# A change to a kernel

A Trainium2 kernel in Tile. Each change is traced through the code before it is run; then its result is given, and at the end why.

## The inputs

From the reference program:

~~~python
D_MODEL = 1024
BATCH = 1
SEQ = 1024
DEPTH = 2
BLOCK = 128
A_HEADS = 8
A_HEAD_DIM = 64
A_WIDTH = A_HEADS * A_HEAD_DIM
DILATED = ((128, 1), (512, 4), (2048, 16))
B_WIDTH = D_MODEL - A_WIDTH
SCONV_WIDTH = 3
IN_SPLITS = (A_WIDTH, A_WIDTH, A_WIDTH, B_WIDTH, B_WIDTH, B_WIDTH)
IN_WIDTH = sum(IN_SPLITS)
RET_HEADS = 4
RET_KDIM = D_MODEL // RET_HEADS
RET_VDIM = 2 * D_MODEL // RET_HEADS
RET_CHUNK = 128
ROPE_BASE = 10000.0
D_FF = 2816
FFN_CONV_WIDTH = 3
EPS = 1e-6
N_EVEN = (DEPTH + 1) // 2
N_ODD = DEPTH // 2
kernel_name = "hybrid_dilated_shortconv_retention_trunk"
_drawn_inputs = setup_inputs
def setup_inputs(seed: int = 0) -> dict:
    key = jax.random.key(seed)
    ks = jax.random.split(key, 24)
    nrm = lambda k, shape, s: jax.random.normal(k, shape, jnp.float32) * s
    gain = lambda k, shape: 1.0 + 0.02 * jax.random.normal(k, shape, jnp.float32)
    D = D_MODEL
    return {
        "x": jax.random.normal(ks[0], (BATCH, SEQ, D), jnp.float32),
        "even_norm": gain(ks[1], (N_EVEN, D)),
        "even_w_in": nrm(ks[2], (N_EVEN, D, IN_WIDTH), D ** -0.5),
        "even_q_gain": gain(ks[3], (N_EVEN, A_HEAD_DIM)),
        "even_k_gain": gain(ks[4], (N_EVEN, A_HEAD_DIM)),
        "even_sconv_w": nrm(ks[5], (N_EVEN, SCONV_WIDTH, B_WIDTH), SCONV_WIDTH ** -0.5),
        "even_w_out": nrm(ks[6], (N_EVEN, A_WIDTH + B_WIDTH, D), (A_WIDTH + B_WIDTH) ** -0.5),
        "odd_norm": gain(ks[7], (N_ODD, D)),
        "ret_wq": nrm(ks[8], (N_ODD, D, RET_HEADS * RET_KDIM), D ** -0.5),
        "ret_wk": nrm(ks[9], (N_ODD, D, RET_HEADS * RET_KDIM), D ** -0.5),
        "ret_wv": nrm(ks[10], (N_ODD, D, RET_HEADS * RET_VDIM), D ** -0.5),
        "ret_wg": nrm(ks[11], (N_ODD, D, RET_HEADS * RET_VDIM), D ** -0.5),
        "ret_gn_gain": gain(ks[12], (N_ODD, RET_HEADS, RET_VDIM)),
        "ret_wo": nrm(ks[13], (N_ODD, RET_HEADS * RET_VDIM, D), (RET_HEADS * RET_VDIM) ** -0.5),
        "ffn_norm": gain(ks[14], (DEPTH, D)),
        "ffn_w_up": nrm(ks[15], (DEPTH, D, 2 * D_FF), D ** -0.5),
        "ffn_conv_w": nrm(ks[16], (DEPTH, FFN_CONV_WIDTH, 2 * D_FF), FFN_CONV_WIDTH ** -0.5),
        "ffn_w_down": nrm(ks[17], (DEPTH, D_FF, D), D_FF ** -0.5),
    }
def setup_inputs(seed=0):
    import zlib
    import numpy as np
    out = dict(_drawn_inputs(seed))
    spreads = {}
    factors = {'even_q_gain': 8.0,
     'even_k_gain': 8.0,
     'odd_norm': 3.258,
     'ret_gn_gain': 6.847,
     'ffn_norm': 2.822}
    for name, (base, spread) in spreads.items():
        noise = np.random.default_rng([zlib.crc32(name.encode()), seed]).standard_normal(out[name].shape)
        drawn = base * np.exp(spread * noise) if base else spread * noise
        out[name] = __import__('jax').numpy.asarray(drawn.astype(out[name].dtype))
    for name, factor in factors.items():
        out[name] = (out[name] * factor).astype(out[name].dtype)
    return out
~~~

## The kernel

This version passes the check below. Parts that the changes do not touch are left out, as marked.

~~~python
from itertools import chain
import numpy as np
import concourse.bass as bass
import concourse.tile as tile
from concourse import mybir
F32 = mybir.dt.float32
F32R = mybir.dt.float32r
AF = mybir.ActivationFunctionType
ALU = mybir.AluOpType
P = 128
T = 1024
D = 1024
NT = T // P
KT = D // P
HALF = 512
DFF = 2816
NFF = DFF // P
AH = 8
EPS = 1e-6
RAW = 3
HL = 6
FILL = 3
PLAN = "s0 q0 s1 q1 r0 t0 s2 q2 c0 r1 t1 s3 q3 c1 r2 t2 c2 r3 h3 t3 c3 h4"
PLAN_LATE = "t0 c0 s2 q2 t1 s3 q3 c1 r2 t2 c2 r3 t3 h3 c3 h4"
SFILL = ((1, 1, 2), (1, 0, 2))
OFILL = ((0, 1, 1, 0), (1, 1, 1, 0))
MIX = (0, 0, 0, 0, 3, 3, 2)
LAST_MIX = (0, 0, 0, 0, 3, 0, 0)
PAIRS = ((0, 2), (1, 3), (4, 6), (5, 7))
ORDER = tuple(t for p in PAIRS for t in p)
PASSES = ((0, 0), (0, 1), (1, 0))
def _constants():
    ident = np.eye(P, dtype=np.float32)
    delta = np.arange(P)[:, None] - (np.arange(T)[None, :] - (T - P))
    count = np.zeros((P, T), np.int64)
    for window, dil in ((128, 1), (512, 4), (2048, 16)):
        count += (delta >= 0) & (delta % dil == 0) & (delta // dil <= window // dil)
    mask = np.where(count > 0, np.log(np.maximum(count, 1)), -1e30).astype(np.float32)
    tri = np.ones((P, HALF), np.float32)
    tri[:, :P] = np.triu(np.ones((P, P), np.float32))
    half = 128
    inv = np.float32(10000.0) ** (-np.arange(half, dtype=np.float32) / np.float32(half))
    ang = (np.arange(T, dtype=np.float32)[:, None] * inv[None, :]).astype(np.float32).astype(np.float64)
    cos, sin = np.cos(ang).T, np.sin(ang).T
    rot = np.zeros((4, 2, P, 4, HALF), np.float32)
    t = np.arange(T, dtype=np.float64)
    for h in range(4):
        lg = np.log1p(-(2.0 ** (-5.0 - h)))
        dq, dk = np.exp(lg * (t - HALF)), np.exp(lg * (HALF - t)) / 16.0
        for i, tab in enumerate((cos * dq, sin * dq, cos * dk, sin * dk)):
            for s in range(2):
                rot[h, s, :, i, :] = tab[:, s * HALF : (s + 1) * HALF]
    return {"c_ident": ident, "c_mask": mask, "c_tri": tri, "c_rot": rot}
def trunk(tc, a):
    nc = tc.nc
    act, dve, pool, pe, sync = nc.scalar, nc.vector, nc.gpsimd, nc.tensor, nc.sync
    PSUM = bass.MemoryType.PSUM
    uid = [0]
    def nm(s):
        uid[0] += 1
        return f"{s}_{uid[0]}"
    class Pool:
        def __init__(self, name, side="left", space=None):
            kw = {} if space is None else {"space": space}
            self.cm = tc.tile_pool(name=nm(name), bufs=1, side=side, **kw)
            self.p = self.cm.__enter__()
        def tile(self, shape, tag, bufs=1, dt=F32):
            return self.p.tile(shape, dt, tag=tag, name=nm(tag), bufs=bufs)
        def close(self):
            self.cm.__exit__(None, None, None)
    def psum_pool(name):
        return Pool(name, space=PSUM)
    def f(ap):
        return ap.bitcast(F32)
    def split(hi, lo, src, eng=None):
        act.copy(hi, src)
        (eng or pool).tensor_tensor(lo, src, f(hi), ALU.subtract)
    cp = Pool("cp")
    wp = Pool("wp")
    xp = Pool("xp")
    sm = Pool("sm")
    ident = cp.tile([P, P], "ident")
    mhalf = cp.tile([P, 8], "mhalf")
    cols = cp.tile([P, 30], "cols")
    qgain = cp.tile([P, 1], "qgain")
    xb = xp.tile([P, NT, D], "xb")
    def load(src, n=512):
        raw = wp.tile([P, 512], "raw", RAW)
        sync.dma_start(out=raw if n == 512 else raw.rearrange("p (a n) -> p a n", n=n), in_=src)
        return raw
    def hilo(src, into=None, eng=None):
        hl = wp.tile([P, 2, 512], "hl", HL, F32R) if into is None else into
        split(hl[:, 0, :], hl[:, 1, :], src, eng)
        return hl
    def col_block(w, c0, half):
        return load(w[half * 512 : (half + 1) * 512, c0 : c0 + P].rearrange("(a p) n -> p a n", p=P), P)
    def row_block(w, r, c0):
        return load(w[r * P : (r + 1) * P, c0 : c0 + 512])
    def w_cols(w, c0):
        b = [hilo(col_block(w, c0, i)) for i in range(2)]
        return lambda s, k: b[k // 4][:, s, (k % 4) * P : (k % 4 + 1) * P]
    def w_rows(w, r):
        return [hilo(row_block(w, r, hf * 512)) for hf in range(2)]
    def rsqrt_mean(out, ss, n, width):
        pool.tensor_scalar(out, ss, 1.0 / n, EPS, ALU.mult, ALU.add)
        pool.tensor_tensor(out, out, mhalf[:, :width], ALU.pow)
    def row_gains(g, parts):
        for i, t in enumerate(parts):
            sync.dma_start(out=t, in_=g[0:1, i * HALF : (i + 1) * HALF].to_broadcast([P, HALF]))
        return parts
    def inverse_rms(xt, junk):
        ss = sm.tile([P, 1], "ss", 4)
        act.activation(junk, xt, AF.Square, accum_out=ss)
        r = sm.tile([P, 1], "rr", 8)
        rsqrt_mean(r, ss, D, 1)
        return r
    def normed(xt, r, g, xn):
        for i in range(2):
            cs = slice(i * HALF, (i + 1) * HALF)
            dve.scalar_tensor_tensor(xn[:, cs], xt[:, cs], r, g[i], ALU.mult, ALU.mult)
        return xn
    def turn(xn, h, bank):
        pt = bank()
        for k in range(4):
            pe.transpose(pt[:, k * P : (k + 1) * P], xn[:, (4 * h + k) * P : (4 * h + k + 1) * P], ident)
        return pt.rearrange("p (k t) -> p k t", k=4)
    def combine(n, pts, xc, t12, t34):
        ts = slice(n * P, (n + 1) * P)
        b11, b12, b21, b22 = pts
        t1, t2, t3, t4 = (
            t[:, i * HALF : (i + 1) * HALF].rearrange("p (k t) -> p k t", k=4) for t in (t12, t34) for i in range(2)
        )
        def put(b, src, eng):
            split(xc[b][:, 0, :, ts], xc[b][:, 1, :, ts], src, eng)
        act.copy(t4, b12)
        dve.tensor_tensor(t1, t4, b11, ALU.subtract)
        put(0, b11, dve)
        dve.tensor_tensor(t3, b22, t4, ALU.subtract)
        dve.tensor_tensor(t2, b22, t1, ALU.subtract)
        put(2, b22, dve)
        dve.tensor_tensor(t4, t2, b21, ALU.subtract)
        put(1, b21, dve)
        for b, t in ((3, t1), (5, t3), (4, t2), (6, t4)):
            put(b, t, pool)
    def strassen(w, c1, c2, xc, fp, banks, out, spare=None):
        np_ = len(banks)
        width = HALF // np_
        helper = pool if np_ == 1 else dve
        def product(u, hl, b, first=True):
            for k in range(4):
                for i, (ws, xs) in enumerate(PASSES):
                    pe.matmul(
                        u, hl[:, ws, k * P : (k + 1) * P], xc[b][:, xs, k, cols_],
                        start=(first and k == 0 and i == 0), stop=(k == 3 and i == 2), skip_group_check=True,
                    )
        def half(u, i):
            return u.rearrange("p (a b t) -> p a b t", a=2, b=2)[:, ps_ : ps_ + 2 // np_, i, :]
        def v(u):
            return u.rearrange("p (a t) -> p a t", t=256)
        def s_tile():
            return fp.tile([P, 512], "s", 3)
        hl = {}
        def weights(name, src, into=None):
            if name not in hl:
                hl[name] = hilo(src, into, helper)
        for n, bank in enumerate(banks):
            cols_, ps_ = slice(n * width, (n + 1) * width), n
            if n == 0:
                a11 = col_block(w, c1, 0)
                weights(11, a11)
                a21, a22 = col_block(w, c2, 0), col_block(w, c2, 1)
                s1, s2, s3 = s_tile(), s_tile(), s_tile()
                dve.tensor_tensor(s1, a21, a22, ALU.add)
                dve.tensor_tensor(s2, s1, a11, ALU.subtract)
                helper.tensor_tensor(s3, a11, a21, ALU.subtract)
                a12 = col_block(w, c1, 1)
                weights(12, a12)
                u1, u2 = fp.tile([P, T], "u", 4), fp.tile([P, T], "u", 4)
            x, y, wb, z = (bank()[:, :width] for _ in range(4))
            product(x, hl[11], 0)
            act.copy(half(u1, 0), v(x))
            if n == 0:
                weights(22, a22)
            yield
            product(y, hl[12], 1)
            dve.tensor_tensor(half(u1, 0), half(u1, 0), v(y), ALU.add)
            if n == 0:
                weights("s2", s2)
            yield
            product(wb, hl[22], 6)
            if n == 0:
                weights("s1", s1)
                s4 = s_tile()
                helper.tensor_tensor(s4, a12, s2, ALU.subtract)
            yield
            product(x, hl["s2"], 4, False)
            act.copy(half(u1, 1), v(x))
            if n == 0:
                weights("s3", s3)
            yield
            product(z, hl["s1"], 3)
            act.copy(half(u2, 1), v(z))
            if n == 0:
                weights("s4", s4, spare() if spare else None)
            yield
            product(x, hl["s3"], 5, False)
            dve.tensor_tensor(half(u2, 1), half(u2, 1), v(x), ALU.add)
            act.copy(half(u2, 0), v(x))
            dve.tensor_tensor(half(u2, 0), half(u2, 0), v(wb), ALU.subtract)
            yield
            product(z, hl["s4"], 2, False)
            dve.tensor_tensor(half(u1, 1), half(u1, 1), v(z), ALU.add)
            if n == np_ - 1:
                out += [u1, u2]
            yield
    def sweep(lhs, ws, tiles, bank, after=None):
        n = len(ws)
        for t in tiles:
            for hf in range(2):
                o = bank()
                for j in range(n):
                    for i, (ls, w) in enumerate(PASSES):
                        pe.matmul(
                            o, lhs[j](ls, t), ws[j][hf][:, w, :],
                            start=(j == 0 and i == 0), stop=(j == n - 1 and i == 2),
                        )
                xs = xb[:, t, hf * 512 : (hf + 1) * 512]
                dve.tensor_tensor(xs, xs, o, ALU.add)
            if after:
                after(t)
            yield
    def run(gen):
        for _ in gen:
            pass
    xtp = Pool("xtp")
    xT = xtp.tile([P, 2, KT, T], "xT", dt=F32R)
    vp = Pool("vp")
    vf = vp.tile([P, NT, HALF], "vf")
    np_ = Pool("nrm", "right")
    w_in = a["even_w_in"][0]
    def load_x(t):
        sync.dma_start(out=xb[:, t, :], in_=a["x"][0, t * P : (t + 1) * P, :])
    load_x(0)
    sync.dma_start(out=ident, in_=a["c_ident"])
    g0 = row_gains(a["even_norm"][0:1], [np_.tile([P, HALF], f"g{i}") for i in range(2)])
    load_x(1)
    r0 = np_.tile([P, P], "r0")
# ... lines 248 to 259 left out
    def sconv(k, j):
        return cols[:, 4 * k + j : 4 * k + j + 1]
    def gncol(h, j):
        return cols[:, 12 + 4 * h + j : 13 + 4 * h + j]
    ps = psum_pool("ps1")
    def n_bank():
        return ps.tile([P, 512], "n", 4)
    def n_rows(t):
        xn = np_.tile([P, D], "xn", 2)
        return normed(xb[:, t, :], inverse_rms(xb[:, t, :], xn), g0, xn)
    xn = n_rows(0)
    for t in range(NT):
        pts = [turn(xn, h, n_bank) for h in range(2)]
# ... lines 273 to 282 left out
    dve.tensor_scalar(qgain, cols[:, 28:29], cols[:, 29:30], 0.125, ALU.mult, ALU.mult)
    def natural(w, c0, half, banks):
        for k in range(KT):
            hl = early.pop(0) if early else hilo(row_block(w, k, c0))
            for t in range(4):
                t0 = (half * 4 + t) * P
                for i, (xs, ws) in enumerate(PASSES):
                    pe.matmul(
                        banks[t], xT[:, xs, k, t0 : t0 + P], hl[:, ws, :],
                        start=(k == 0 and i == 0), stop=(k == KT - 1 and i == 2),
                    )
    flip = [0]
    def four_banks():
        flip[0] ^= 1
        return [ps.tile([P, 512], "nu"[flip[0]], 4) for _ in range(4)]
    xq = xb.rearrange("p (c two) d -> p c two d", two=2)
    for isk in (1, 0):
        for half in range(2):
            banks = four_banks()
            natural(w_in, 512 * isk, half, banks)
            for t in range(4):
                tt = half * 4 + t
                sq = np_.tile([P, 512], "sq", 2)
                act.activation(sq, banks[t], AF.Square)
                ss = np_.tile([P, AH], "ss8", 4)
                dve.tensor_reduce(ss, sq.rearrange("p (h d) -> p h d", h=AH), mybir.AxisListType.X, ALU.add)
                r = np_.tile([P, AH], "rr8", 4)
# ... lines 310 to 317 left out
        banks = four_banks()
# ... lines 319 to 325 left out
    msk = tp.tile([P, T], "msk")
    sync.dma_start(out=msk, in_=a["c_mask"])
    def halves(w, c0):
        hl = w_cols(w, c0)
        for hf in range(2):
            u = ps.tile([P, 512], "u", 2)
            for k in range(KT):
                for i, (ws, xs) in enumerate(PASSES):
                    pe.matmul(
                        u, hl(ws, k), xT[:, xs, k, hf * 512 : (hf + 1) * 512],
                        start=(k == 0 and i == 0), stop=(k == KT - 1 and i == 2),
                    )
                yield None
            yield slice(hf * 512, (hf + 1) * 512), u
    def gated_conv(c):
        z = tp.tile([P, T], "z")
# ... lines 342 to 357 left out
    def softmax(qk, head, qb):
        h0 = head * 64
        probs = []
        for i in (2 * qb, 2 * qb + 1):
            nk = (i + 1) * P
            pr_ = tp.tile([P, T], "p", 4)
            mx = None
            for k0 in range(0, nk, 512):
                n = min(512, nk - k0)
                sp = ps.tile([P, 512], "s", 3)
# ... lines 368 to 372 left out
                m2 = tp.tile([P, 1], "mx", 8)
# ... lines 374 to 378 left out
            ng = tp.tile([P, 1], "ng", 4)
            dve.tensor_scalar(ng, mx, -1.0, None, ALU.mult)
            dn = tp.tile([P, 1], "dn", 4)
            act.activation(pr_[:, :nk], pr_[:, :nk], AF.Exp, bias=ng, accum_out=dn)
            rd = tp.tile([P, 1], "rd", 4)
# ... lines 384 to 387 left out
    def weigh(probs, vh, st, head, qb, fill):
        h0 = head * 64
        pv = ps.tile([P, 256], "pv")
        def product(ph, blocks):
            for kb, col, n in blocks:
                for s in range(2):
                    pe.matmul(
                        pv[:, 256 - n :], vh[:, kb, head].rearrange("p s d -> p (s d)"),
                        ph[:, s, col : col + n], start=(kb == 0 and s == 0), stop=(kb == 2 * qb + 1 and s == 1),
                    )
        held = None
        for kg in range(qb + 1):
            pt = ps.tile([P, 512], "pt", 2)
# ... lines 401 to 407 left out
            ph = tp.tile([P, 2, 512], "ph", 2, dt=F32R)
# ... lines 409 to 416 left out
        tmp = tp.tile([64, 256], "pvt", 2)
        act.copy(tmp, pv[64:128, :])
        dve.tensor_tensor(st[h0 : h0 + 64, qb * 256 : (qb + 1) * 256], pv[0:64, :], tmp, ALU.add)
    def heads(pr, fill):
        qk = tp.tile([P, 2, 2, T], "qk", dt=F32R)
        for half in range(2):
            for s in (1, 0):
                pt = ps.tile([P, 512], "pt", 2)
# ... lines 425 to 436 left out
    def values(pr):
        vh = tp.tile([P, NT, 2, 2, 64], "vh", dt=F32R)
        vs = vf[:, :, pr * P : (pr + 1) * P].rearrange("p t (h d) -> p t h d", h=2)
        act.copy(vh[:, :, :, 0, :], vs)
        dve.tensor_tensor(vh[:, :, :, 1, :], vs, f(vh[:, :, :, 0, :]), ALU.subtract)
        return vh
    w_out = a["even_w_out"][0]
    mix = {}
    def gather(js, into, src=None):
        for j in js:
            hl = into.tile([P, 2, T], "h" if j == 6 else f"ab{j}", dt=F32R)
            split(hl[:, 0, :], hl[:, 1, :], xb[:, j, :] if src is None else src, dve if j in (1, 5, 0, 6) else None)
            mix[j] = hl
            if src is None:
                load_x(j)
    def project(js, tiles, bank, after=None):
        return sweep(
            [lambda s, t, h=mix[j]: h[:, s, t * P : (t + 1) * P] for j in js],
            [w_rows(w_out, (j // 2) + (4 if j % 2 else 0)) for j in js], tiles, bank, after,
        )
    def u_bank():
        return ps.tile([P, 512], "u", 2)
# ... lines 459 to 473 left out
    steps = filler()
    def fill(n):
        for _ in range(n):
            next(steps, None)
    units = [(pr, qb, head) for pr in range(4) for qb in range(4) for head in range(2)]
    st3 = tp.tile([P, T], "st3")
    at = {"heads": 1, "values": 1, "pairs": 0}
    qk, vh = heads(0, lambda n: None), values(0)
    held = softmax(qk, 0, 0)
    for n, (pr, qb, head) in enumerate(units):
        probs = held
        if n + 1 < len(units):
            pr2, qb2, head2 = units[n + 1]
            if pr2 != pr:
                qk = heads(pr2, fill)
                at["heads"] += 1
                if pr2 == 3:
                    load_x(6)
            held = softmax(qk, head2, qb2)
        fill(FILL)
        weigh(probs, vh, st3 if pr == 3 else xb[:, 2 * pr, :], head, qb, fill)
        if n + 1 < len(units) and pr2 != pr:
            vh = values(pr2)
            at["values"] += 1
            at["pairs"] += 1
    run(steps)
    mp = mix["mp"]
    gather((6,), mp, st3)
    tp.close()
    ps.close()
    ps = psum_pool("ps3")
    def o_bank():
        return ps.tile([P, 512], "o", 4)
    def b_bank():
        return ps.tile([P, 512], "b", 4)
    for js in ((0, 2), (4,)):
        run(project(js, ORDER, o_bank))
    mix["ab"].close()
    wk = Pool("wk")
    xcp = {}
    def open_xc():
        for b in (2, 5, 3, 4, 6, 1, 0):
            xcp[b] = Pool("xc", "right")
    def close_xc(*parts):
        for b in parts:
            xcp[b].close()
    def xc_tiles():
        return [xcp[b].tile([P, 2, 4, HALF], "xc", dt=F32R) for b in range(7)]
    open_xc()
    def u_tile():
        return mp.tile([P, T], "u", 4)
    def h_tile():
        return mp.tile([P, 2, T], "h", dt=F32R)
    class Norming:
        def __init__(self, g):
            self.g = row_gains(g, [wk.tile([P, HALF], "s", 3) for _ in range(2)])
            self.r, self.rows, self.pts = {}, {}, {}
        def play(self, plan, xc=None, sweep=None, head=None):
            for what, n in plan.split():
                n = int(n)
                if what in "sh":
                    for _ in range(2 if what == "s" else n):
                        next(sweep if what == "s" else head)
                elif what == "q":
                    self.r[n] = [
                        inverse_rms(xb[:, t, :], wk.tile([P, T], "s", 3, mybir.dt.bfloat16)) for t in PAIRS[n]
                    ]
                elif what == "r":
                    self.rows[n] = [normed(xb[:, t, :], r, self.g, u_tile()) for t, r in zip(PAIRS[n], self.r[n])]
                elif what == "t":
                    self.pts[n] = [turn(xn, h, b_bank) for h in range(2) for xn in self.rows[n]]
                else:
                    combine(n, self.pts[n], xc, u_tile(), u_tile())
    def first_block(w, c1, c2, xc):
        us = []
        def spare():
            return h_tile().rearrange("p s (a n) -> p (s a) n", a=2)[:, :2, :]
        return strassen(w, c1, c2, xc, Both, (o_bank, b_bank), us, spare), us
    class Both:
        @staticmethod
        def tile(shape, tag, bufs):
            return (mp if tag == "u" else wk).tile(shape, tag, bufs)
    xc = xc_tiles()
    nrm = Norming(a["ffn_norm"][0:1])
    head = first_block(a["ffn_w_up"][0], 0, NFF * P, xc)
    nrm.play(PLAN, xc, project((6,), ORDER, o_bank), head[0])
    def ffn(l, xc, head, tail):
        w_up, w_down = a["ffn_w_up"][l], a["ffn_w_down"][l]
        cc = wk.tile([P, 132], "cc")
        cw = a["ffn_conv_w"][l].rearrange("k (j c) -> k j c", c=P)
        def conv_columns():
            rows = u_tile()
            sync.dma_start(out=rows[:88, :P], in_=cw[0:2].rearrange("k j c -> (k j) c"))
            sync.dma_start(out=rows[:44, P : 2 * P], in_=cw[2])
            pc = o_bank()
            pe.transpose(pc[:, :88], rows[:88, :P], ident[:88, :88])
            pe.transpose(pc[:, 88:132], rows[:44, P : 2 * P], ident[:44, :44])
            dve.tensor_copy(cc, pc[:, :132])
        def wcol(k, j):
            return cc[:, 44 * k + j : 44 * k + j + 1]
        def conv(j, us, ranges):
            cs = u_tile(), u_tile()
            if len(ranges) == 1:
                h = h_tile()
                h = [h[:, :, :HALF], h[:, :, HALF:]]
            else:
                h = [wp.tile([P, 2, HALF], "hl", HL, F32R) for _ in ranges]
            for t0, t1 in ranges:
                for jj, u, c in ((NFF + j, us[1], cs[1]), (j, us[0], cs[0])):
                    act.mul(c[:, t0:t1], u[:, t0:t1], wcol(2, jj))
                    for d in (1, 2):
                        s0 = max(t0, d)
                        dve.scalar_tensor_tensor(
                            c[:, s0:t1], u[:, s0 - d : t1 - d], wcol(2 - d, jj), c[:, s0:t1], ALU.mult, ALU.add
                        )
                c = cs[0][:, t0:t1]
                act.activation(c, c, AF.Silu)
                dve.tensor_tensor(c, c, cs[1][:, t0:t1], ALU.mult)
                for i in range(t0, t1, HALF):
                    split(h[i // HALF][:, 0], h[i // HALF][:, 1], cs[0][:, i : i + HALF])
            return h
        def down(j, h, tiles, after=None):
            def lhs(s, t):
                return h[t // 4][:, s, t % 4 * P : (t % 4 + 1) * P]
            return sweep([lhs], [w_rows(w_down, j)], tiles, o_bank, after)
        d = iter(())
        for j in range(NFF):
            last = j == NFF - 1
            us = head[1] if j == 0 else []
            steps = head[0] if j == 0 else strassen(w_up, j * P, (NFF + j) * P, xc, Both, (b_bank,), us)
            for n, _ in enumerate(steps):
                for _ in range((MIX, LAST_MIX)[last][n]):
                    next(d, None)
            if j == 0:
                conv_columns()
            h = conv(j, us, ((0, HALF), (HALF, T)) if last else ((0, T),))
            run(d)
            if not last:
                d = down(j, h, range(NT))
        tail(lambda tiles, after=None: down(NFF - 1, h, tiles, after))
    nxt = {}
    def to_ret(down):
        nxt["xc"] = xc_tiles()
        nrm = Norming(a["odd_norm"][0:1])
        nxt["head"] = first_block(a["ret_wq"][0], 0, P, nxt["xc"])
        nrm.play(PLAN, nxt["xc"], down(ORDER), nxt["head"][0])
    ffn(0, xc, head, to_ret)
    dp = Pool("dp", space=bass.MemoryType.DRAM)
    scr = dp.tile([48, P, T], "scr")
    xc = nxt["xc"]
    pairs = []
    for h in range(4):
        for name, n in (("ret_wq", 2), ("ret_wk", 2), ("ret_wv", 4), ("ret_wg", 4)):
            pairs += [(a[name][0], (h * n + i) * P, name == "ret_wg") for i in range(0, n, 2)]
    def fetch(t, h, i, n, half):
        ts = slice(half * HALF, (half + 1) * HALF)
        sync.dma_start(out=t, in_=scr[h * 12 + i : h * 12 + i + n, :, ts].rearrange("a p t -> p a t"))
        return t
    def table(t, h, half, s):
        sync.dma_start(out=t, in_=a["c_rot"][h, half, :, 2 * s : 2 * s + 2, :])
        return t
    def pair_tile():
        return u_tile().rearrange("p (a t) -> p a t", a=2)
    def fetch_q(h, half):
        q = f(h_tile()).rearrange("p s (a t) -> p s a t", a=2)
        return table(q[:, 0], h, half, 0), fetch(q[:, 1], h, 0, 2, half)
    def fetch_k(h, half):
        return table(rt[0].tile([P, 2, HALF], "tab"), h, half, 1), fetch(pair_tile(), h, 2, 2, half)
    rt = {}
    wo = a["ret_wo"][0]
    def rotate(s, tab, raw):
        u0, u1, cs, sn = raw[:, 0, :], raw[:, 1, :], tab[:, 0, :], tab[:, 1, :]
        dst = rt[1].tile([P, 2, 2, HALF], f"qk{s}", dt=F32R)
        r = rt[0].tile([P, 2, HALF], "kf") if s else pair_tile()
        for i in range(2):
            t = wk.tile([P, HALF], "s", 3)
            dve.tensor_tensor(t, u1, (sn, cs)[i], ALU.mult)
            dve.tensor_tensor(r[:, i, :], u0, (cs, sn)[i], ALU.mult)
            (dve if i == s else pool).tensor_tensor(r[:, i, :], r[:, i, :], t, (ALU.subtract, ALU.add)[i])
        split(dst[:, 0], dst[:, 1], r, dve if s else pool)
        return dst, r
    def values_h(vt, bank=b_bank):
        v = rt[2].tile([P, 2, 4, HALF], "v", dt=F32R)
        for t in range(4):
            pt = bank()
            for c in range(4):
                pe.transpose(pt[:, c * P : (c + 1) * P], vt[:, c, t * P : (t + 1) * P], ident)
            act.copy(v[:, 0, t, :], pt)
            dve.tensor_tensor(v[:, 1, t, :], pt, f(v[:, 0, t, :]), ALU.subtract)
        return v
    SOFF = (0, 512, 896, 1152)
    def scores(q, k):
        sT = rt[3].tile([P, 2, 1280], "sT", dt=F32R)
        for j in range(4):
# ... lines 668 to 675 left out
            t = wk.tile([P, HALF], "s", 3)
# ... lines 677 to 679 left out
    def key_rows(kf):
        kn = rt[3].tile([P, 4, HALF], "ky", dt=F32R).rearrange("p t (s d) -> p t s d", s=2)
        for t in range(4):
            pt = b_bank()
            for d in range(2):
                pe.transpose(pt[:, d * P : (d + 1) * P], kf[:, d, t * P : (t + 1) * P], ident)
            act.copy(kn[:, t, 0, :], pt[:, :256])
            dve.tensor_tensor(kn[:, t, 1, :], pt[:, :256], f(kn[:, t, 0, :]), ALU.subtract)
        return kn
    def first_state(kn, v):
# ... lines 690 to 697 left out
        st = rt[3].tile([P, 2, 2, HALF], "st", dt=F32R)
# ... lines 699 to 702 left out
    def outputs(half, q, v, sT, st):
        y = f(rt[3].tile([P, 4, HALF], "ky", dt=F32R))
        for t in range(4):
# ... lines 706 to 714 left out
            bs, mv, r = rt[3].tile([P, 6], "bs", 2), rt[3].tile([P, 2], "mv", 2), sm.tile([P, 1], "rr", 8)
# ... lines 716 to 721 left out
    def gated(h, y, gt, last):
        yT = [yp.tile([P, 2, 2, HALF], "ya", dt=F32R)]
        yT.append(
            h_tile().rearrange("p s (c t) -> p s c t", c=2) if last else yp.tile([P, 2, 2, HALF], "yb", dt=F32R)
        )
        for c in range(4):
            pt = b_bank()
            for t in range(4):
                pe.transpose(pt[:, t * P : (t + 1) * P], y[:, t, c * P : (c + 1) * P], ident)
            dve.scalar_tensor_tensor(gt[:, c, :], pt, gncol(h, c), gt[:, c, :], ALU.mult, ALU.mult)
            d = yT[c // 2][:, :, c % 2]
            split(d[:, 0], d[:, 1], gt[:, c, :], (pool, dve)[c % 2])
        return yT
    def wo_sweep(half, h, yT, g, tiles, after=None):
        def lhs(j):
            return lambda s, t: yT[g][:, s, j, (t - 4 * half) * P : (t - 4 * half + 1) * P]
        return sweep(
            [lhs(j) for j in range(2)], [w_rows(wo, h * 4 + 2 * g + j) for j in range(2)], tiles, o_bank, after
        )
    def fetch_v(h, half):
        return fetch(rt[0].tile([P, 4, HALF], "vt"), h, 4, 4, half)
    def fetch_g(h, half):
        return fetch(rt[3].tile([P, 4, HALF], "gt"), h, 8, 4, half)
    unit0 = {}
    def last_block(steps):
        raw_q = fetch_q(0, 0)
        raw_k = fetch(pair_tile(), 0, 2, 2, 0)
        yield next(steps)
        close_xc(0)
        rt[0] = Pool("rt0")
        unit0["v"] = fetch_v(0, 0)
        unit0["tri"] = rt[0].tile([P, HALF], "tri")
        sync.dma_start(out=unit0["tri"], in_=a["c_tri"])
        yield next(steps)
        close_xc(1)
        rt[1] = Pool("rt1")
        unit0["q"] = rotate(0, *raw_q)
        unit0["k"] = rotate(1, table(rt[0].tile([P, 2, HALF], "tab"), 0, 0, 1), raw_k)
        yield next(steps)
        close_xc(6)
        rt[2] = Pool("rt2")
        unit0["vs"] = values_h(unit0["v"], o_bank)
        yield from steps
        close_xc(4, 3, 5, 2)
        rt[3] = Pool("rt3")
    for n, (w, c0, gate) in enumerate(pairs):
        us = [] if n else nxt["head"][1]
        steps = strassen(w, c0, c0 + P, xc, Both, (b_bank,), us) if n else nxt["head"][0]
        run(steps if n + 1 < len(pairs) else last_block(steps))
        for i, u in enumerate(us):
            if gate:
                act.activation(u, u, AF.Silu)
            act.dma_start(out=scr[2 * n + i], in_=u)
    yp = Pool("yp")
    units = [(h, half) for h in range(4) for half in range(2)]
    (q, _), (k, kf) = unit0["q"], unit0["k"]
    v, gt = unit0["vs"], fetch_g(0, 0)
    steps = iter(())
    for n, (h, half) in enumerate(units):
        more = n + 1 < len(units)
        sT = scores(q, k)
        fill(SFILL[half][0])
# ... lines 784 to 795 left out
        if more:
            run(steps)
        else:
            fill(2)
        yT = gated(h, y, gt, not more)
        if not more:
            run(steps)
            nrm = Norming(a["ffn_norm"][1:2])
            nrm.play("q0 r0 q1 r1")
        if more:
            gt = fetch_g(*units[n + 1])
            tiles = range(4 * half, 4 * half + 4)
            steps = chain(*[wo_sweep(half, h, yT, g, tiles) for g in range(2)])
    run(wo_sweep(half, h, yT, 0, ORDER[4:]))
    for p in (yp, rt[3], rt[2], rt[1], rt[0]):
        p.close()
    open_xc()
    xc = xc_tiles()
    head = first_block(a["ffn_w_up"][1], 0, NFF * P, xc)
    nrm.play(PLAN_LATE, xc, wo_sweep(half, h, yT, 1, ORDER[4:]), head[0])
    def to_out(down):
        run(down(range(NT), lambda t: sync.dma_start(out=a["out"][0, t * P : (t + 1) * P, :], in_=xb[:, t, :])))
    ffn(1, xc, head, to_out)
    close_xc(0, 1, 6, 4, 3, 5, 2)
    for p in (ps, dp, wk, mp, sm, xp, wp, cp):
        p.close()
_INS = [
    "x", "even_norm", "even_w_in", "even_q_gain", "even_k_gain", "even_sconv_w", "even_w_out",
    "odd_norm", "ret_wq", "ret_wk", "ret_wv", "ret_wg", "ret_gn_gain", "ret_wo",
    "ffn_norm", "ffn_w_up", "ffn_conv_w", "ffn_w_down",
]
def kernel(**inputs):
    import concourse.bacc as bacc
    from concourse.bass_utils import run_bass_kernel_spmd
    nc = bacc.Bacc("TRN2", target_bir_lowering=False, num_devices=1)
    arrays, aps = {}, {}
    for name, v in [(n, inputs[n]) for n in _INS] + list(_constants().items()):
        v = np.ascontiguousarray(v)
        arrays[f"in_{name}"] = v
        aps[name] = nc.dram_tensor(f"in_{name}", v.shape, mybir.dt.from_np(v.dtype), kind="ExternalInput").ap()
    aps["out"] = nc.dram_tensor("out_0", (1, T, D), F32, kind="ExternalOutput").ap()
    with tile.TileContext(nc) as tc:
        trunk(tc, aps)
    r = run_bass_kernel_spmd(nc, [arrays], core_ids=[0])
    return r.results[0]["out_0"]
~~~

## The check

Each version is built for the chip and then run in the instruction-level simulator with its race detector on. The run must end, and the outputs must be finite and agree with the reference within bounds. A version can fail by a data race, a semaphore race, a deadlock, NaN or inf, wrong values, a read of memory that it has not written, or a refusal by the build. The simulator fills memory that was never written with NaN and refuses most reads of bytes that still belong to an earlier tile. Tile gives a tile its slot at its first write; tiles of one tag take their slots in the order in which the code first writes them, while other ready work may be reordered; a deadlock over slots is found when the kernel is built.

## Change 1, to the kernel above

~~~diff
--- before.py
+++ after.py
@@ -17,17 +17,21 @@
 NFF = DFF // P
 AH = 8
 EPS = 1e-6
-RAW = 3
-HL = 6
+RAW = 5
+HL = 7
+KH = NFF // 2
+AHEAD = 3
 FILL = 3
-PLAN = "s0 q0 s1 q1 r0 t0 s2 q2 c0 r1 t1 s3 q3 c1 r2 t2 c2 r3 h3 t3 c3 h4"
-PLAN_LATE = "t0 c0 s2 q2 t1 s3 q3 c1 r2 t2 c2 r3 t3 h3 c3 h4"
+PLAN = "s0 q0 s1 q1 r0 t0 s2 q2 c0 r1 t1 s3 q3 c1 r2 t2 c2 r3 h4 t3 c3 h4"
+PLAN_LATE = "t0 c0 s2 q2 t1 s3 q3 c1 r2 t2 c2 r3 t3 h4 c3 h4"
+PLAN_DOWN = (
+    "a0 d2 a1 d2 a2 d2 a3 d5 A0 A1 b0 b1 B0 B1",
+    "d3 t0 c0 d3 t1 c1 d3 h1 d2 b2 A2 B2 b3 h1 t2 c2 h2 A3 B3 t3 c3 h4",
+)
 SFILL = ((1, 1, 2), (1, 0, 2))
 OFILL = ((0, 1, 1, 0), (1, 1, 1, 0))
-MIX = (0, 0, 0, 0, 3, 3, 2)
-LAST_MIX = (0, 0, 0, 0, 3, 0, 0)
-PAIRS = ((0, 2), (1, 3), (4, 6), (5, 7))
-ORDER = tuple(t for p in PAIRS for t in p)
+PAIRS = (((0, 2), (1, 3), (4, 6), (5, 7)), ((0, 4), (1, 5), (2, 6), (3, 7)))
+ORDER = tuple(t for p in PAIRS[0] for t in p)
 PASSES = ((0, 0), (0, 1), (1, 0))
 def _constants():
     ident = np.eye(P, dtype=np.float32)
@@ -62,6 +66,8 @@
     class Pool:
         def __init__(self, name, side="left", space=None):
             kw = {} if space is None else {"space": space}
+            if space is None:
+                kw["reuse_waits"] = "tile"
             self.cm = tc.tile_pool(name=nm(name), bufs=1, side=side, **kw)
             self.p = self.cm.__enter__()
         def tile(self, shape, tag, bufs=1, dt=F32):
@@ -142,7 +148,7 @@
         put(1, b21, dve)
         for b, t in ((3, t1), (5, t3), (4, t2), (6, t4)):
             put(b, t, pool)
-    def strassen(w, c1, c2, xc, fp, banks, out, spare=None):
+    def strassen(w, c1, c2, xc, fp, banks, out, spare=None, lay=0):
         np_ = len(banks)
         width = HALF // np_
         helper = pool if np_ == 1 else dve
@@ -154,6 +160,8 @@
                         start=(first and k == 0 and i == 0), stop=(k == 3 and i == 2), skip_group_check=True,
                     )
         def half(u, i):
+            if lay:
+                return u.rearrange("p (b a t) -> p b a t", a=2, b=2)[:, i, ps_ : ps_ + 2 // np_, :]
             return u.rearrange("p (a b t) -> p a b t", a=2, b=2)[:, ps_ : ps_ + 2 // np_, i, :]
         def v(u):
             return u.rearrange("p (a t) -> p a t", t=256)
@@ -175,6 +183,8 @@
                 helper.tensor_tensor(s3, a11, a21, ALU.subtract)
                 a12 = col_block(w, c1, 1)
                 weights(12, a12)
+                if np_ == 2:
+                    yield
                 u1, u2 = fp.tile([P, T], "u", 4), fp.tile([P, T], "u", 4)
             x, y, wb, z = (bank()[:, :width] for _ in range(4))
             product(x, hl[11], 0)
@@ -525,30 +535,33 @@
     def h_tile():
         return mp.tile([P, 2, T], "h", dt=F32R)
     class Norming:
-        def __init__(self, g):
-            self.g = row_gains(g, [wk.tile([P, HALF], "s", 3) for _ in range(2)])
+        def __init__(self, g, lay=0):
+            self.g = row_gains(g, [wk.tile([P, HALF], "g", 2) for _ in range(2)])
+            self.pairs = PAIRS[lay]
             self.r, self.rows, self.pts = {}, {}, {}
         def play(self, plan, xc=None, sweep=None, head=None):
             for what, n in plan.split():
                 n = int(n)
-                if what in "sh":
+                if what in "sdh":
                     for _ in range(2 if what == "s" else n):
-                        next(sweep if what == "s" else head)
-                elif what == "q":
-                    self.r[n] = [
-                        inverse_rms(xb[:, t, :], wk.tile([P, T], "s", 3, mybir.dt.bfloat16)) for t in PAIRS[n]
-                    ]
-                elif what == "r":
-                    self.rows[n] = [normed(xb[:, t, :], r, self.g, u_tile()) for t, r in zip(PAIRS[n], self.r[n])]
+                        next(head if what == "h" else sweep)
+                elif what in "qab":
+                    for i in {"q": (0, 1), "a": (0,), "b": (1,)}[what]:
+                        t = self.pairs[n][i]
+                        self.r[t] = inverse_rms(xb[:, t, :], wk.tile([P, T], "s", 3, mybir.dt.bfloat16))
+                elif what in "rAB":
+                    for i in {"r": (0, 1), "A": (0,), "B": (1,)}[what]:
+                        t = self.pairs[n][i]
+                        self.rows[t] = normed(xb[:, t, :], self.r[t], self.g, u_tile())
                 elif what == "t":
-                    self.pts[n] = [turn(xn, h, b_bank) for h in range(2) for xn in self.rows[n]]
+                    self.pts[n] = [turn(self.rows[t], h, b_bank) for h in range(2) for t in self.pairs[n]]
                 else:
                     combine(n, self.pts[n], xc, u_tile(), u_tile())
-    def first_block(w, c1, c2, xc):
+    def first_block(w, c1, c2, xc, lay=0):
         us = []
         def spare():
             return h_tile().rearrange("p s (a n) -> p (s a) n", a=2)[:, :2, :]
-        return strassen(w, c1, c2, xc, Both, (o_bank, b_bank), us, spare), us
+        return strassen(w, c1, c2, xc, Both, (o_bank, b_bank), us, spare, lay), us
     class Both:
         @staticmethod
         def tile(shape, tag, bufs):
@@ -557,7 +570,118 @@
     nrm = Norming(a["ffn_norm"][0:1])
     head = first_block(a["ffn_w_up"][0], 0, NFF * P, xc)
     nrm.play(PLAN, xc, project((6,), ORDER, o_bank), head[0])
-    def ffn(l, xc, head, tail):
+    dp = Pool("dp", space=bass.MemoryType.DRAM)
+    hs = dp.tile([NFF, P, T], "hs")
+    ts = dp.tile([KH, P, HALF], "ts")
+    def down_steps(w):
+        q = {}
+        pools = {"a": Pool("qa"), "b": None}
+        def tile(tag="b"):
+            if pools["b"] is None and tag == "b":
+                close_xc(6, 4, 3, 5, 2)
+                pools["b"] = Pool("qb")
+            return pools[tag].tile([P, HALF], "q", KH if tag == "a" else 4 * KH)
+        def lhs(i, j, k, into=None):
+            t = tile() if into is None else into
+            sync.dma_start(out=t, in_=hs[j * KH + k, :, i * HALF : (i + 1) * HALF])
+            return t
+        def raw():
+            return wp.tile([P, HALF], "raw", RAW)
+        def rhs(i, j, k):
+            return row_block(w, i * KH + k, j * HALF)
+        def s_tile():
+            return wk.tile([P, HALF], "s", 3)
+        def add(o, x, y, op, eng=dve):
+            eng.tensor_tensor(o, x, y, op)
+            return o
+        def load_1(k):
+            q["11", k] = lhs(0, 0, k, tile("a"))
+            return q["11", k], rhs(0, 0, k)
+        def load_2(k):
+            q["12", k] = lhs(0, 1, k)
+            return q["12", k], rhs(1, 0, k)
+        def plain(k, l, r):
+            return [(hilo(l), hilo(r, None, dve))]
+        def load_56(k):
+            q["22", k] = lhs(1, 1, k)
+            r = u_tile()
+            sync.dma_start(out=r, in_=w[k * P : (k + 1) * P, :])
+            return lhs(1, 0, k, raw()), q["22", k], r[:, :HALF], r[:, HALF:], rhs(1, 1, k)
+        def make_56(k, a21, a22, b11, b12, b22):
+            s1, t1 = add(s_tile(), a21, a22, ALU.add), add(s_tile(), b12, b11, ALU.subtract)
+            p5 = hilo(s1), hilo(t1)
+            q["s2", k] = s2 = add(tile(), s1, q["11", k], ALU.subtract)
+            q["t2", k] = t2 = add(tile(), b22, t1, ALU.subtract)
+            add(q["11", k], q["11", k], a21, ALU.subtract, pool)
+            return [p5, (hilo(s2, None, dve), hilo(t2, None, dve))]
+        def load_37(k):
+            return rhs(1, 1, k), rhs(0, 1, k)
+        def make_37(k, b22, b12):
+            s4, t3 = add(q["12", k], q["12", k], q["s2", k], ALU.subtract), add(s_tile(), b22, b12, ALU.subtract)
+            return [(hilo(s4, None, dve), hilo(b22)), (hilo(q["11", k]), hilo(t3, None, dve))]
+        def quarter(src, eng=None):
+            hl = wp.tile([P, 2, 512], "hl", HL, F32R)
+            split(hl[:, 0, :256], hl[:, 1, :256], src, eng)
+            return hl
+        def load_4(k):
+            return (rhs(1, 0, k),)
+        def make_4(k, b21):
+            t4 = add(q["t2", k], b21, q["t2", k], ALU.subtract)
+            r = quarter(q["22", k][:, :256]), hilo(t4, None, dve)
+            act.dma_start(out=ts[k], in_=t4)
+            return [r]
+        def load_4b(k):
+            t4, a22 = raw(), raw()
+            sync.dma_start(out=t4, in_=ts[k])
+            sync.dma_start(out=a22[:, :256], in_=hs[KH + k, :, HALF + 256 : T])
+            return t4, a22
+        def make_4b(k, t4, a22):
+            return [(quarter(a22[:, :256]), hilo(t4, None, dve))]
+        x, y = [o_bank() for _ in range(4)], [b_bank() for _ in range(4)]
+        def product(l, r, banks, cols, start, stop):
+            for o, c in zip(banks, cols):
+                for i, (ls, ws) in enumerate(PASSES):
+                    pe.matmul(
+                        o, l[:, ls, c * P : (c + 1) * P], r[:, ws, :],
+                        start=(start and i == 0), stop=(stop and i == 2), skip_group_check=True,
+                    )
+        def evict(banks, t0, j):
+            for n, o in enumerate(banks):
+                c = xb[:, t0 + n, j * HALF : (j + 1) * HALF]
+                dve.tensor_tensor(c, c, o, ALU.add)
+        four, two = range(4), range(2)
+        groups = (
+            (load_1, plain, [(x, four, True)], lambda: evict(x, 0, 0)),
+            (load_2, plain, [(y, four, True)], lambda: evict(y, 0, 0)),
+            (load_56, make_56, [(y, four, True), (x, four, False)], lambda: (evict(y, 4, 1), evict(x, 0, 1))),
+            (load_37, make_37, [(y, four, False), (x, four, False)], lambda: (evict(y, 0, 1), evict(x, 4, 1))),
+            (load_4, make_4, [(x[:2], two, False)], lambda: evict(x[:2], 4, 0)),
+            (load_4b, make_4b, [(x[2:], two, False)], lambda: evict(x[2:], 6, 0)),
+        )
+        steps = [(g, k) for g in range(len(groups)) for k in range(KH)]
+        loaded, made = {}, {}
+        for n in range(-2 * AHEAD, len(steps)):
+            m = n + 2 * AHEAD
+            if m < len(steps):
+                g, k = steps[m]
+                loaded[m] = groups[g][0](k)
+            m = n + AHEAD
+            if 0 <= m < len(steps):
+                g, k = steps[m]
+                made[m] = groups[g][1](k, *loaded.pop(m))
+            if n < 0:
+                yield
+                continue
+            g, k = steps[n]
+            for (l, r), (banks, cols, start) in zip(made.pop(n), groups[g][2]):
+                product(l, r, banks, cols, start and k == 0, k == KH - 1)
+            if k == KH - 1:
+                groups[g][3]()
+            if (g, k) == (4, KH - 1):
+                for p in "ba":
+                    pools[p].close()
+            yield
+    def ffn(l, xc, head, lay, tail):
         w_up, w_down = a["ffn_w_up"][l], a["ffn_w_down"][l]
         cc = wk.tile([P, 132], "cc")
         cw = a["ffn_conv_w"][l].rearrange("k (j c) -> k j c", c=P)
@@ -571,54 +695,57 @@
             dve.tensor_copy(cc, pc[:, :132])
         def wcol(k, j):
             return cc[:, 44 * k + j : 44 * k + j + 1]
-        def conv(j, us, ranges):
+        def conv(j, us):
             cs = u_tile(), u_tile()
-            if len(ranges) == 1:
-                h = h_tile()
-                h = [h[:, :, :HALF], h[:, :, HALF:]]
-            else:
-                h = [wp.tile([P, 2, HALF], "hl", HL, F32R) for _ in ranges]
-            for t0, t1 in ranges:
-                for jj, u, c in ((NFF + j, us[1], cs[1]), (j, us[0], cs[0])):
-                    act.mul(c[:, t0:t1], u[:, t0:t1], wcol(2, jj))
-                    for d in (1, 2):
-                        s0 = max(t0, d)
-                        dve.scalar_tensor_tensor(
-                            c[:, s0:t1], u[:, s0 - d : t1 - d], wcol(2 - d, jj), c[:, s0:t1], ALU.mult, ALU.add
-                        )
-                c = cs[0][:, t0:t1]
-                act.activation(c, c, AF.Silu)
-                dve.tensor_tensor(c, c, cs[1][:, t0:t1], ALU.mult)
-                for i in range(t0, t1, HALF):
-                    split(h[i // HALF][:, 0], h[i // HALF][:, 1], cs[0][:, i : i + HALF])
-            return h
-        def down(j, h, tiles, after=None):
-            def lhs(s, t):
-                return h[t // 4][:, s, t % 4 * P : (t % 4 + 1) * P]
-            return sweep([lhs], [w_rows(w_down, j)], tiles, o_bank, after)
-        d = iter(())
+            for jj, u, c in ((NFF + j, us[1], cs[1]), (j, us[0], cs[0])):
+                act.mul(c, u, wcol(2, jj))
+                for d in (1, 2):
+                    dve.scalar_tensor_tensor(c[:, d:], u[:, :-d], wcol(2 - d, jj), c[:, d:], ALU.mult, ALU.add)
+            act.activation(cs[0], cs[0], AF.Silu)
+            dve.tensor_tensor(cs[0], cs[0], cs[1], ALU.mult)
+            return cs[0]
+        held = []
+        def store():
+            for j, h in held:
+                act.dma_start(out=hs[j], in_=h)
+            held.clear()
+        done = [0]
+        def advance(n):
+            for _ in range(n):
+                next(d[0])
+            done[0] += n
+        def until(g):
+            advance(2 * AHEAD + g * KH - done[0])
+        d = []
         for j in range(NFF):
-            last = j == NFF - 1
             us = head[1] if j == 0 else []
-            steps = head[0] if j == 0 else strassen(w_up, j * P, (NFF + j) * P, xc, Both, (b_bank,), us)
+            steps = head[0] if j == 0 else strassen(
+                w_up, j * P, (NFF + j) * P, xc, Both, (b_bank,), us, lay=lay
+            )
             for n, _ in enumerate(steps):
-                for _ in range((MIX, LAST_MIX)[last][n]):
-                    next(d, None)
+                if n == 2:
+                    store()
+                if j == NFF - 1 and n >= 1:
+                    if n == 1:
+                        close_xc(0, 1)
+                        d.append(down_steps(w_down))
+                    advance(1)
             if j == 0:
                 conv_columns()
-            h = conv(j, us, ((0, HALF), (HALF, T)) if last else ((0, T),))
-            run(d)
-            if not last:
-                d = down(j, h, range(NT))
-        tail(lambda tiles, after=None: down(NFF - 1, h, tiles, after))
+            held.append((j, conv(j, us)))
+        advance(4)
+        store()
+        tail(until, d[0])
     nxt = {}
-    def to_ret(down):
+    def to_ret(until, down):
+        until(4)
+        nrm = Norming(a["odd_norm"][0:1], 1)
+        nrm.play(PLAN_DOWN[0], sweep=down)
+        open_xc()
         nxt["xc"] = xc_tiles()
-        nrm = Norming(a["odd_norm"][0:1])
-        nxt["head"] = first_block(a["ret_wq"][0], 0, P, nxt["xc"])
-        nrm.play(PLAN, nxt["xc"], down(ORDER), nxt["head"][0])
-    ffn(0, xc, head, to_ret)
-    dp = Pool("dp", space=bass.MemoryType.DRAM)
+        nxt["head"] = first_block(a["ret_wq"][0], 0, P, nxt["xc"], 1)
+        nrm.play(PLAN_DOWN[1], nxt["xc"], down, nxt["head"][0])
+    ffn(0, xc, head, 0, to_ret)
     scr = dp.tile([48, P, T], "scr")
     xc = nxt["xc"]
     pairs = []
@@ -766,7 +893,7 @@
         rt[3] = Pool("rt3")
     for n, (w, c0, gate) in enumerate(pairs):
         us = [] if n else nxt["head"][1]
-        steps = strassen(w, c0, c0 + P, xc, Both, (b_bank,), us) if n else nxt["head"][0]
+        steps = strassen(w, c0, c0 + P, xc, Both, (b_bank,), us, lay=1) if n else nxt["head"][0]
         run(steps if n + 1 < len(pairs) else last_block(steps))
         for i, u in enumerate(us):
             if gate:
@@ -813,10 +940,27 @@
     xc = xc_tiles()
     head = first_block(a["ffn_w_up"][1], 0, NFF * P, xc)
     nrm.play(PLAN_LATE, xc, wo_sweep(half, h, yT, 1, ORDER[4:]), head[0])
-    def to_out(down):
-        run(down(range(NT), lambda t: sync.dma_start(out=a["out"][0, t * P : (t + 1) * P, :], in_=xb[:, t, :])))
-    ffn(1, xc, head, to_out)
-    close_xc(0, 1, 6, 4, 3, 5, 2)
+    def to_out(until, down):
+        def put(t, cs=slice(0, D)):
+            sync.dma_start(out=a["out"][0, t * P : (t + 1) * P, cs], in_=xb[:, t, cs])
+        until(4)
+        next(down)
+        next(down)
+        for t in range(4):
+            put(t)
+            next(down)
+        for t in (6, 7):
+            put(t, slice(HALF, D))
+        for _ in range(5):
+            next(down)
+        next(down)
+        next(down)
+        for t in (4, 5):
+            put(t)
+        run(down)
+        for t in (6, 7):
+            put(t, slice(0, HALF))
+    ffn(1, xc, head, 0, to_out)
     for p in (ps, dp, wk, mp, sm, xp, wp, cp):
         p.close()
 _INS = [
@@ -827,7 +971,7 @@
 def kernel(**inputs):
     import concourse.bacc as bacc
     from concourse.bass_utils import run_bass_kernel_spmd
-    nc = bacc.Bacc("TRN2", target_bir_lowering=False, num_devices=1)
+    nc = bacc.Bacc("TRN2", target_bir_lowering=False, num_devices=1, dynamic_dma_scratch_size=1024)
     arrays, aps = {}, {}
     for name, v in [(n, inputs[n]) for n in _INS] + list(_constants().items()):
         v = np.ascontiguousarray(v)
~~~

### Trace

1. The hunks in order.
 - Constants: RAW 3→5, HL 6→7, KH=11, AHEAD=3, new plans, two PAIRS layouts, MIX gone.
 - `Pool`: `reuse_waits="tile"` for SBUF pools.
 - `strassen`: `lay` changes the `half` view of u; an extra `yield` when np_==2.
 - `Norming`: gains move from tag "s" to tag "g" (2 slots); per-tile commands a, b, A, B; command d.
 - `down_steps`: Winograd down projection over DRAM `hs`, `ts`, pools qa/qb, tags raw, hl, s, u, and all 8 PSUM banks.
 - `ffn`: `conv` returns a u tile that is stored to `hs`; the per-j down sweep is gone.
 - `to_ret`, `to_out`: driven by `until`. Retention blocks use `lay=1`. The final `close_xc` is gone. The DMA scratch becomes 1024 bytes.

2. Algebra. With A_ij = token half i, contraction half j, and B_ij = row half i, column half j, `load_1` and `load_2` give P1=A11·B11 and P2=A12·B21. Both are evicted to (tiles 0–3, columns 0): C11 is right. In `make_56`, S1=A21+A22, T1=B12−B11, S2=S1−A11, T2=B22−T1; then q11 becomes A11−A21=S3, after S2 has read it. y=P5 is added to C22; x=P1+P6 is added to C12. In group 37, y=P5+P3 (S4=A12−S2, B22) goes to C12, and x+=P7 (S3·T3) goes to C22. C12=P1+P6+P5+P3 and C22=P5+P1+P6+P7, both right. `make_4` forms B21−T2=−T4, so x gives C21=P1+P6+P7−P4. Tiles 4,5 use q22[:, :256]; tiles 6,7 use `hs[KH+k, :, HALF+256:T]`. Right.

3. PSUM bits. Does `start=False` add onto x after a `stop` and a read? The Trainium skill's PSUM page says last_mm has no effect, bits stay set until the next first_mm on the bank, and a synchronised read in mid-group is allowed. Each bank of x holds one tile and gets one start, in P1. y gets `True` in groups 1 and 2, the second after its eviction, and `False` in group 3. x is never restarted. Closed.

4. Generator counts. Yields run n=−6..65, 72 in all. The last block advances six times (n=−6..−1), then `advance(4)` reaches n=3, done=10. `until(4)` makes 50, reaching n=43, the end of group 3. In `to_ret`, d sums to 2+2+2+5=11 (n=44..54) and 3+3+3+2=11 (n=55..65): 72, so no StopIteration. In `to_out`, 6 nexts reach n=49, 5 reach 54, 2 reach 56, and `run` finishes.

5. Are xb rows final when read? a0..a3 take tiles 0–3 after n=43: C11, C12 done. b0, b1 take tiles 4,5 after n=54, where `evict(x[:2], 4, 0)` ran. b2, b3 take 6,7 after n=65. In `to_out`, columns 512.. of 6,7 go out after group 3, and columns 0..511 after `run(down)`. Each store follows its last eviction.

6. DRAM. `hs[j]` is stored in block j+1 at n==2; hs[21] is stored after `advance(4)`. Its first read is step 21, loaded at n=15. hs[0..9] are loaded earlier and were stored blocks before. `ts[k]` is written by `make_4` at n=41+k and read by `load_4b` at n=49+k. Both come from a tracked DRAM pool, so the wait on the writer is generated; no bytes are read before they are written.

7. Pools. `close_xc(0, 1)` runs at n==1, after products on xc[0] and xc[1] were issued. The rest close at the first `tile("b")`, in `load_2` of step 11 at n=5, after the last block. Opening order 2,5,3,4,6,1,0 is closed as 0,1 then 6,4,3,5,2, a proper stack. qb closes before qa at n=54; the last q access, `make_4` of step 54, was at n=51. Group 5 uses only raw, hl and DRAM. Slots: qa holds 11; qb holds A12, A22, S2, T2 at 11 each, 44=4·KH.

8. Space. In KiB: raw 10, hl 28, xb 32, u 16, h 8, s 6, g 4, cc, ident and small columns under 1.7, giving about 105.6; xc adds 112, so about 217.6. Before, it was about 205.6 against 224−16=208. Growth is 12 and the scratch shrinks by 15, so the limit is about 223. qa+qb = 22+88 = 110 ≤ 112; qa beside five xc is 22+80 = 102. The smaller scratch serves the Pool queue's DMA descriptors; printed DMAs use only sync and act. Retention and early phases grow by at most 12 and 8. It fits.

9. hl slots. Group 56 makes four hl per step three steps ahead, so up to 16 for 7 slots: a cycle? hl tile i waits for the release of an earlier one, which needs products that read only hl tiles made earlier in tag order; one product needs two adjacent tiles. Products may be scheduled past a blocked write, so no cycle. In the last strassen block the seven hl tiles (s4 at n index 4 inside the generator) precede down's first `make` at the same index's advance. Closed.

10. raw and u. Loads run six steps ahead with two raws per step on five slots; a blocked load waits on makes whose inputs were loaded earlier, so progress is monotone. `load_56` takes one u per step: at load m, makes up to m−4 are issued, which fits 4 slots. The u tiles of block 21 and the stored cs precede them.

11. The riskiest slot: after the first h1 in PLAN_DOWN[1], s1, s2, s3 fill all three "s" slots, and b2 then needs one for its junk. Is this a circle? s1 is freed by `weights("s1", s1)`, in a later h2. That needs hl slots for 11, 12, 22, s2, s1: five of seven, once down's products have run, with nothing that depends on b2. The raws a11, a21, a22, a12 take four of five. So `weights("s1")` can run ahead, the junk takes the slot and is released at once, then b3, then s4, which frees s2. No circle.

12. u and banks in that plan. A0, A1, B0, B1 fill four u; t0 frees two for c0, t1 two for c1. A2, B2, then u1 at the second h1 makes three; t2 frees the rows for c2. A3, B3, t3, c3 repeat this; u2 is first written in h4, at its second step. Head n=0 uses o banks, asked for only after n=65 released x; t uses b banks, free after group 3. Head needs columns 0..255, from c0 and c1; columns 256.. come from c2, c3 before its second half. "rr" has 8 live, 8 slots.

13. Layout. `lay=1` pairs (0,4),(1,5),(2,6),(3,7): i=0 is tokens 0–511, with column block a at 256 each. `(b a t)`[:, i, a-slice] matches. All retention blocks pass lay=1; both ffn calls use lay 0 with PAIRS[0]. PLAN's h4+h4=8 is the new weights yield plus seven.

14. New operands: Pool works on SBUF only (`add(q11…, pool)`, `split`); evictions are on VectorE with one PSUM input; matmul outputs are 512 fp32, one bank. `quarter` writes 256 columns, and `product` with c in (0,1) reads only those.

15. Weighing: no fault found. What `reuse_waits="tile"` does and whether a 1024-byte scratch is accepted rest on the builder. The riskiest access is b2's junk in tag "s", closed by `weights("s1", s1)`, which waits for nothing behind it. The forecast is a pass, with residual risk in slot scheduling.

Verdict before the run: it passes the check (chance of passing: 77 in 100).

### Result

The version passed the check. It also gave the right result on a Trainium2 chip.

## Why change 1 passed

A near version deadlocked:

~~~text
DeadlockException: Deadlock detected!
Tile s_2156_10670 (needed by I-10673, InstTensorTensor from kernel.py::182) is waiting for a slot of tag 's' of pool 'wk_1108' (bufs=3); all of that tag's slots are held by s_2036_10190, s_2037_10191, s_2155_10669.
Tile raw_2202_11021 (needed by I-11022, InstDMACopy from kernel.py::95) is waiting for a slot of tag 'raw' of pool 'wp_2' (bufs=5); all of that tag's slots are held by raw_2151_10660, raw_2153_10665, raw_2158_10675, raw_2199_11014, raw_2201_11019.
If the tiles on a line above must be live at the same time, raise bufs= for their tag or give some of them another tag.
  line 981, in kernel: with tile.TileContext(nc) as tc:
~~~

From that version to this one:

~~~diff
--- before.py
+++ after.py
@@ -537,5 +537,5 @@
     class Norming:
         def __init__(self, g, lay=0):
-            self.g = row_gains(g, [wk.tile([P, HALF], "s", 3) for _ in range(2)])
+            self.g = row_gains(g, [wk.tile([P, HALF], "g", 2) for _ in range(2)])
             self.pairs = PAIRS[lay]
             self.r, self.rows, self.pts = {}, {}, {}
~~~

The tightest place is tag "s" of `wk`, with 3 slots. `PLAN_DOWN[1]` runs the first `h1` before `b2 A2 B2 b3` and `A3 B3`. That step writes s1, s2 and s3; `b2` then asks for its junk in "s". The gains therefore stay out of that tag here: `row_gains(g, [wk.tile([P, HALF], "g", 2) for _ in range(2)])`. With them in "g", s1, s2 and s3 fit, `weights("s1", s1)` later frees s1, and the junk goes in.

The near version kept the gains in "s". Its message shows the result: s_2036 and s_2037, likely the two gains, and s_2155, likely s1, hold all three slots, while s_2156, likely s2, waits. The gains are read until the last `normed`, B3, which needs the junk of `b3`; in the tag's order that junk comes after s2. So s2 waits for the gains and the gains wait for s2. The held raw tiles raw_2151, raw_2153 and raw_2158, likely a11, a21 and a12, follow from it, as s2, s3 and s4 never run.

The kernel before had gains in "s" too; its `PLAN` put `r3` before the first `h3`. The rule, tag order over limited slots, comes from the stated check and the message.

The trace in hindsight. Step 11 decided it: it walked s1, s2, s3 and the junk of b2 and found the release of s1 free of any circle. It rests on the gains being in "g", listed in step 1.

Step 10, "two raws per step": `load_1`, `load_2` and `load_4` take one; `load_56`, `load_37` and `load_4b` take two.

Step 12, ""rr" has 8 live": eight are allocated, but in the written order of `PLAN_DOWN` at most four are live.

The result shows, on the doubts of step 15, that `reuse_waits="tile"` and the 1024-byte scratch are accepted, and the pools fit.

To carry over. When a plan moves a block's first step ahead of the last use of long-lived tiles, count the slots of each tag they share with that block's tiles, in first-write order.
